# A change to a kernel

A Trainium2 kernel in Tile. Each change is traced through the code before it is run; then its result is given, and at the end why.

## The inputs

From the reference program:

~~~python
D_MODEL = 1024
BATCH = 1
SEQ = 512
DEPTH = 1
CHUNK = 64
D_MIX = D_MODEL
ATTN_HEADS = 8
ATTN_KV_HEADS = 2
HEAD_DIM = 64
ATTN_GROUP = ATTN_HEADS // ATTN_KV_HEADS
WINDOW = 128
WIN_CHUNKS = WINDOW // CHUNK
BAND = (WIN_CHUNKS + 1) * CHUNK
D_ATTN = ATTN_HEADS * HEAD_DIM
D_KV = ATTN_KV_HEADS * HEAD_DIM
POOL_WINDOWS = (2, 4, 8, 16)
POOL_GROUPS = len(POOL_WINDOWS)
D_POOL = D_MIX - D_ATTN
POOL_GROUP_DIM = D_POOL // POOL_GROUPS
D_IN = D_ATTN + 2 * D_KV + D_POOL
REL_BUCKETS = 32
REL_MAX_DIST = 128
PEER_KEYS = 128
PEER_EXPERTS = PEER_KEYS * PEER_KEYS
PEER_HEADS = 8
PEER_TOPK = 16
PEER_QDIM = 256
PEER_HALF = PEER_QDIM // 2
PEER_TOKEN_BLOCK = 128
EPS = 1e-6
NEG_INF = -1e30
DEPTH_2 = 2
GRID_W = 64
CTX_LEN = 256
N_MIXERS = 4
NORM_EPS = 1e-6
ROPE_THETA = 10000.0
BLOCK = 128
NEG_INF_2 = -1e30
DIFF_HEADS = D_MODEL // (2 * HEAD_DIM)
DIFF_V_DIM = 2 * HEAD_DIM
DIFF_QK_WIDTH = 2 * DIFF_HEADS * HEAD_DIM
DIFF_V_WIDTH = DIFF_HEADS * DIFF_V_DIM
def setup_inputs(seed=0):
    out = dict(first_inputs(seed))
    for name, value in second_inputs(seed + 1).items():
        if name != "x":
            out[name + "_2"] = value
    return out
def setup_inputs(seed=0):
    import zlib
    import numpy as np
    out = dict(_drawn_inputs(seed))
    spreads = {}
    factors = {'norm1_g': 4.196,
     'q_norm_g': 8.0,
     'k_norm_g': 8.0,
     'attn_sinks': 8.0,
     'pool_scale': 4.859,
     'norm2_g': 49.881,
     'norm2_2': 10.149,
     'diff_q_norm_2': 8.0,
     'diff_k_norm_2': 8.0,
     'diff_lam_q1_2': 64.0,
     'diff_lam_k1_2': 64.0,
     'diff_lam_q2_2': 200.0,
     'diff_lam_k2_2': 8.0,
     'diff_subln_2': 40.296,
     'rel_bias': 3.129,
     'sc_w_in_2': 3.597,
     'sc_conv_w_2': 3.606,
     'sc_w_out_2': 3.606}
    for name, (base, spread) in spreads.items():
        noise = np.random.default_rng([zlib.crc32(name.encode()), seed]).standard_normal(out[name].shape)
        drawn = base * np.exp(spread * noise) if base else spread * noise
        out[name] = jnp.asarray(drawn.astype(out[name].dtype))
    for name, factor in factors.items():
        out[name] = (out[name] * factor).astype(out[name].dtype)
    return out
~~~

## The kernel

This version passes the check below. Parts that the changes do not touch are left out, as marked.

~~~python
import math
from contextlib import ExitStack, contextmanager
from functools import partial
import numpy as np
import concourse.bass as bass
import concourse.tile as tile
from concourse import mybir
from concourse._compat import with_exitstack
from concourse.masks import make_identity
F32 = mybir.dt.float32
F32R = mybir.dt.float32r
F16 = mybir.dt.float16
U32 = mybir.dt.uint32
I32 = mybir.dt.int32
AF = mybir.ActivationFunctionType
ALU = mybir.AluOpType
AX = mybir.AxisListType
PSUM = bass.MemoryType.PSUM
DRAM = bass.MemoryType.DRAM
P = 128
D = 1024
KT = 8
T = 512
NT = 4
CTX = 256
EPS = 1e-6
NEG = -1e30
LAM_INIT = 0.8 - 0.6 * math.exp(-0.3 * 0)
SQRT_MAX = 1.8446742e19
FF = 2816
FKT = FF // P
TB = 16
NG = 64
HALVES = ((0, 256), (256, T))
ND = T - NG
NB = ND // TB
NACT = 10
NSP = 32
NPRE = 10
NPH = 8
PMB = 4
CROWS = [(0, 1, 16), (1, 2, 8), (2, 3, 5), (3, 4, 4), (4, 5, 3), (5, 8, 2), (8, 16, 1)]
COFF = [0, 16, 24, 29, 33, 36, 38, 40] + list(range(42, 50))
NCAND = 50
GS = 16384.0
VEC = {}
def _vec_layout():
    at = 0
    for name, n in (
        ("norm1_g", 8), ("norm2_g", 8), ("n1_0", 8), ("n1_1", 8), ("n2_0", 8), ("n2_1", 8),
        ("ada_b", 96), ("pool_scale", 4), ("qn", 1), ("kn", 1), ("dqn", 1), ("dkn", 1),
        ("subln", 1), ("conv", 24),
    ):
        VEC[name] = (at, n)
        at += n
    return at
NVEC = _vec_layout()
@with_exitstack
def decoder_kernel(ctx: ExitStack, tc: tile.TileContext, I, out):
    nc = tc.nc
    V, A, G, PE = nc.vector, nc.scalar, nc.gpsimd, nc.tensor
    const = ctx.enter_context(tc.tile_pool(name="const", bufs=1))
    res = ctx.enter_context(tc.tile_pool(name="res", bufs=1))
    wp = ctx.enter_context(tc.tile_pool(name="wp", bufs=4))
    scr = ctx.enter_context(tc.tile_pool(name="scr", bufs=4))
    sm = ctx.enter_context(tc.tile_pool(name="sm", bufs=4))
    mmp = ctx.enter_context(tc.tile_pool(name="mmp", bufs=2, space=PSUM))
    aux = [None, 0]
    drp = ctx.enter_context(tc.tile_pool(name="drp", bufs=1, space=DRAM))
    ident = const.tile([P, P], F32, name="ident")
    make_identity(nc, ident)
    ones = const.tile([P, P], F32, name="ones")
    V.memset(ones, 1.0)
    ident16 = const.tile([P, P], F16, name="ident16")
    V.tensor_copy(ident16, ident)
    mhalf = const.tile([P, 8], F32, name="mhalf")
    V.memset(mhalf, -0.5)
    vec = const.tile([P, NVEC], F32, name="vec")
    nc.sync.dma_start(vec, I["vec"])
    sel = const.tile([P, 8, 16], F32, name="sel")
    nc.gpsimd.dma_start(sel, I["sel"])
    def vc(name, j=0):
        return vec[:, VEC[name][0] + j:VEC[name][0] + j + 1]
    x = res.tile([P, KT, T], F32, name="x")
    for j in range(KT):
        nc.sync.dma_start(x[:, j], I["x"][:, j])
    hi = res.tile([P, KT, T], F32R, name="hi")
    lo = res.tile([P, KT, T], F32R, name="lo")
    acc = res.tile([P, T], F32, name="acc")
    turn = [0]
    def mm_tile(name="mm"):
        turn[0] += 1
        if aux[0] is not None and turn[0] % (aux[1] // 2 + 1):
            return aux[0].tile([P, T], F32, tag="ax", name=name)
        return mmp.tile([P, T], F32, tag="mm", name=name)
    ax_tile = mm_tile
    @contextmanager
    def aux_pool(name, bufs=6):
        with tc.tile_pool(name=name, bufs=bufs, space=PSUM) as p:
            aux[:] = p, bufs
            yield
            aux[0] = None
    def load_w(src, n=8, pool_lo=False):
        raw = wp.tile([P, 8, P], F32, tag="raw", name="raw", bufs=3)
        wh = wp.tile([P, 8, P], F32R, tag="wh", name="wh")
        wl = wp.tile([P, 8, P], F32R, tag="wl", name="wl")
        nc.sync.dma_start(raw[:, :n], src)
        A.activation(wh[:, :n], raw[:, :n], AF.Copy)
        (G if pool_lo else V).tensor_tensor(wl[:, :n], raw[:, :n], wh[:, :n].bitcast(F32), ALU.subtract)
        return wh, wl
    def mm3(ps, w, xh, xl, n=8, n0=0, start=True, stop=True):
        wh, wl = w
        for i in range(n):
            s = start and i == 0
            PE.matmul(ps, wh[:, i], xh(i), start=s, stop=False)
            PE.matmul(ps, wh[:, i], xl(i), start=False, stop=False)
            PE.matmul(ps, wl[:, i], xh(i), start=False, stop=stop and i == n - 1)
    def part3(ps, w, xh, xl, i, c0, c1, first, last):
        wh, wl = w
        PE.matmul(ps, wh[:, i], xh(i)[:, c0:c1], start=first, stop=False)
        PE.matmul(ps, wh[:, i], xl(i)[:, c0:c1], start=False, stop=False)
        PE.matmul(ps, wl[:, i], xh(i)[:, c0:c1], start=False, stop=last)
    def linear(srcs, evac, xh=None, xl=None, N=T, n=8, pool_lo=False, head=None, tail=None, between=None):
        xh = xh or (lambda i: hi[:, i])
        xl = xl or (lambda i: lo[:, i])
        order = list(range(n))
        j0, j1 = 0, len(srcs)
        if head:
            j0 = 4
            ws = [load_w(src, n, pool_lo) for src in srcs[:4]]
            for c0, c1 in head:
                pss = [mm_tile()[:, :c1 - c0] for _ in ws]
                for i in order:
                    for w, ps in zip(ws, pss):
                        part3(ps, w, xh, xl, i, c0, c1, i == order[0], i == order[-1])
                    if between:
                        between()
                for j, ps in enumerate(pss):
                    evac(j, ps, c0, c1)
        if tail:
            j1 -= 4
        for j in range(j0, j1):
            w = load_w(srcs[j], n, pool_lo)
            ps = mm_tile()[:, :N]
            for i in order:
                part3(ps, w, xh, xl, i, 0, N, i == order[0], i == order[-1])
            evac(j, ps, 0, N)
        if tail:
            ranges, then = tail
            ws = [load_w(src, n, pool_lo) for src in srcs[j1:]]
            for c0, c1 in ranges:
                for j, w in enumerate(ws):
                    ps = mm_tile()[:, :c1 - c0]
                    for i in order:
                        part3(ps, w, xh, xl, i, c0, c1, i == order[0], i == order[-1])
                    evac(j1 + j, ps, c0, c1)
                then(c0, c1)
    def split(h, l, src, scale=None):
        if scale is None:
            A.activation(h, src, AF.Copy)
            V.tensor_tensor(l, src, h.bitcast(F32), ALU.subtract)
        else:
            A.activation(h, src, AF.Copy, scale=scale)
            V.scalar_tensor_tensor(l, src, scale, h.bitcast(F32), ALU.mult, ALU.subtract)
    def ss_add(xt, j, c0, c1, a):
        if j == 0:
            A.activation(a[:, c0:c1], xt[:, j, c0:c1], AF.Square)
        else:
            sq = scr.tile([P, T], F32, tag="s2k", name="sq")
            A.activation(sq[:, :c1 - c0], xt[:, j, c0:c1], AF.Square)
            V.tensor_tensor(a[:, c0:c1], a[:, c0:c1], sq[:, :c1 - c0], ALU.add)
    def rpow(dst, src_ap, n, scale, shape=None):
        t = sm.tile([P, 8], F32, tag="rp", name="rp")
        tv = t[:, :n] if shape is None else t[:, :n].rearrange("p (a b) -> p a b", a=shape[0])
        V.tensor_scalar(tv, src_ap, scale, EPS, ALU.mult, ALU.add)
        G.tensor_tensor(dst, t[:, :n], mhalf[:, :n], ALU.pow)
    def head_rstd(dst, rows, nt):
        rw = scr.tile([P, T], F32, tag="s2k", name="rw")
# ... lines 179 to 184 left out
        m = sm.tile([P, 64], F32, tag="hm", name="hm", bufs=2)
        y = sm.tile([P, 64], F32, tag="hy", name="hy", bufs=2)
# ... lines 187 to 192 left out
    def head_rows(dst, r, nt):
        pt = ax_tile("pt")
        for t in range(nt):
            PE.transpose(pt[:16, t * P:(t + 1) * P], r[:, t], ident)
        A.activation(dst[:16, :nt * P], pt[:16, :nt * P], AF.Copy)
    def add_sq(rows, src, j, first, last, c0=0, c1=T):
        sq = scr.tile([P, T], F32, tag="s2k", name="sq")
        A.activation(sq[:, :c1 - c0], src, AF.Square)
        PE.matmul(rows[:16, c0:c1], sel[:, j], sq[:, :c1 - c0], start=first, stop=last)
    def rstd_bc(a, c0, c1):
        n, nt = c1 - c0, (c1 - c0) // P
        ps = mm_tile("ssp")
        for t in range(nt):
            PE.matmul(ps[:, t * P:(t + 1) * P], a[:, c0 + t * P:c0 + (t + 1) * P], ones, start=True, stop=True)
        r = sm.tile([P, 4], F32, tag="r4", name="r4")
        rpow(r[:, :nt], ps[:, :n].rearrange("p (t n) -> p t n", n=P)[:, :, 0], nt, 1.0 / D)
        pb = mm_tile("rbc")
        for t in range(nt):
            PE.matmul(pb[:, t * P:(t + 1) * P], r[:, t:t + 1].to_broadcast([P, P]), ident, start=True, stop=True)
        return pb[:, :n]
    def norm_apply(xt, c0, c1, a, acol, shcol, oh, ol):
        pb = rstd_bc(a, c0, c1)
        for k in range(KT):
            a0 = scr.tile([P, T], F32, tag="s2k", name="a0")[:, :c1 - c0]
            h, l = oh[:, k, c0:c1], ol[:, k, c0:c1]
            V.scalar_tensor_tensor(a0, xt[:, k, c0:c1], acol(k), pb, ALU.mult, ALU.mult)
            if shcol is None:
                split(h, l, a0)
            else:
                A.activation(h, a0, AF.Identity, bias=shcol(k))
                V.scalar_tensor_tensor(l, a0, shcol(k), h.bitcast(F32), ALU.add, ALU.subtract)
    def normer(acol, shcol=None):
        return lambda c0, c1: norm_apply(x, c0, c1, acc, acol, shcol, hi, lo)
    def add_res(gcol=None, ss=True):
        def ev(j, ps, c0, c1):
            if gcol is None:
                V.tensor_tensor(x[:, j, c0:c1], x[:, j, c0:c1], ps, ALU.add)
            else:
                V.scalar_tensor_tensor(x[:, j, c0:c1], ps, gcol(j), x[:, j, c0:c1], ALU.mult, ALU.add)
            if ss:
                ss_add(x, j, c0, c1, acc)
        return ev
# ... lines 235 to 237 left out
    mod = res.tile([P, 2, 48], F32, name="mod")
    cmod = res.tile([P, 16], F32, name="cmod")
    acols = res.tile([P, 5, 8], F32, name="acols")
    with tc.tile_pool(name="mix", bufs=1) as mx:
        bias = mx.tile([P, 8, 256], F32, name="bias")
        nc.gpsimd.dma_start(bias, I["bias"])
        sink = mx.tile([P, 8], F32, name="sink")
        nc.gpsimd.dma_start(sink, I["sinks"].to_broadcast([P, 8]))
        rcnt = mx.tile([P, 4, 16], F32, name="rcnt")
        nc.gpsimd.dma_start(rcnt, I["rcnt"])
        poolw = mx.tile([P, 4, P], F32, name="poolw")
        nc.gpsimd.dma_start(poolw, I["pool_w"])
        q1 = mx.tile([P, 4, T], F32, name="q1")
        k1 = mx.tile([P, T], F32, name="k1")
        vT = mx.tile([P, T], F32, name="vT")
        pch = mx.tile([P, 4, T], F32, name="pch")
        vpad = mx.tile([P, NT, 2, P], F32, name="vpad")
        ah = mx.tile([P, 4, T], F32R, name="ah")
        al = mx.tile([P, 4, T], F32R, name="al")
# ... lines 257 to 259 left out
        rb = mx.tile([P, T], F32, name="rb")
# ... lines 261 to 278 left out
        selT = mx.tile([16, P], F32, name="selT")
        nc.gpsimd.dma_start(selT, I["selT"][:, 4])
        rqk = mx.tile([P, NT, 16], F32, name="rqk")
        head_rstd(rqk, rows1, NT)
        rq8 = mx.tile([P, NT, 8], F32, name="rq8")
        V.tensor_scalar(rq8, rqk[:, :, 0:8], 0.125, None, ALU.mult)
        gqk = mx.tile([P, 1], F32, name="gqk")
        V.tensor_tensor(gqk, vc("qn"), vc("kn"), ALU.mult)
        krow = mx.tile([16, T], F32, name="krow")
        head_rows(krow, rqk, NT)
        kb = ax_tile("kb")
        PE.matmul(kb, selT, krow, start=True, stop=True)
        V.scalar_tensor_tensor(k1, k1, gqk, kb, ALU.mult, ALU.mult)
        auxs.__exit__(None, None, None)
        s2c = tc.tile_pool(name="s2a", bufs=2, space=PSUM)
# ... lines 294 to 296 left out
        for t in range(NT):
            k0 = max(t - 1, 0) * P
            nk = (t + 1) * P - k0
            sb = mx.tile([P, 8, 256], F32, tag="sb", name="sb", bufs=2)
            for ip in range(2):
                ps = s2p.tile([P, 2, 2, 256], F32, tag="s2", name="s")
                for i2 in range(2):
                    for hf in range(2):
                        pr = slice(hf * 64, hf * 64 + 64)
                        PE.matmul(ps[:, hf, i2, :nk], q1[pr, 2 * ip + i2, t * P:(t + 1) * P], k1[pr, k0:k0 + nk],
                                  start=True, stop=True)
                for i2 in range(2):
                    for hf in range(2):
# ... lines 310 to 312 left out
            m = sm.tile([P, 8], F32, tag="m8", name="m8")
            V.tensor_reduce(m, sb[:, :, :nk], AX.X, ALU.max)
            V.tensor_tensor(m, m, sink, ALU.max)
            es = sm.tile([P, 8], F32, tag="es", name="es")
            V.tensor_tensor(es, sink, m, ALU.subtract)
            V.tensor_scalar(m, m, -1.0, None, ALU.mult)
            den = sm.tile([P, 8], F32, tag="den", name="den")
# ... lines 320 to 328 left out
            for s, (hf, kj) in enumerate(steps):
# ... lines 330 to 332 left out
                pT = scr.tile([P, T], F32, tag="s2k", name="pT")
                if s % 2:
                    V.tensor_copy(pT, pt)
                else:
                    A.activation(pT, pt, AF.Copy)
                PE.matmul(po, vpad[:, k0 // P + kj, hf], pT, start=s == 0, stop=s == len(steps) - 1)
            pov = po.rearrange("p (i n) -> p i n", n=P)
            split(ah[:, :, t * P:(t + 1) * P], al[:, :, t * P:(t + 1) * P], pov)
        auxs.__exit__(None, None, None)
        s2c.__exit__(None, None, None)
        auxs = aux_pool("ax3")
        auxs.__enter__()
        linear([I["w_in"][6 + j] for j in range(4)], lambda j, ps, c0, c1: ev_in(6 + j, ps))
        for g in range(4):
            cur = pch[:, g]
            for lv in range(g + 1):
                sh = 1 << lv
                nxt = mx.tile([P, T], F32, tag="pw", name="pw", bufs=2)
# ... lines 351 to 353 left out
            d = mx.tile([P, T], F32, tag="pd", name="pd", bufs=2)
            V.scalar_tensor_tensor(d, cur, 1.0 / (2 << g), pch[:, g], ALU.mult, ALU.subtract)
            V.tensor_tensor(d[:, :16], cur[:, :16], rcnt[:, g], ALU.mult)
            V.tensor_tensor(d[:, :16], d[:, :16], pch[:, g, :16], ALU.subtract)
            ps = mm_tile("pm")
            PE.matmul(ps, poolw[:, g], d, start=True, stop=True)
            split(hi[:, 4 + g], lo[:, 4 + g], ps, vc("pool_scale", g))
        linear([I["w_out"][j] for j in range(KT)], add_res(),
               lambda i: ah[:, i] if i < 4 else hi[:, i], lambda i: al[:, i] if i < 4 else lo[:, i],
               tail=(HALVES, normer(lambda k: vc("norm2_g", k))))
        auxs.__exit__(None, None, None)
    def col(t2, j):
        return t2[:, j:j + 1]
    gdr = drp.tile([NB, P, P, TB], F32, name="gdr")
    adr = drp.tile([NSP, P, ND], F32, name="adr") if NSP else None
    exc = tc.tile_pool(name="ex", bufs=1)
    ex = exc.__enter__()
    if NG:
        h2n = ex.tile([P, D], F32, name="h2n")
        idx = ex.tile([P, NG], I32, name="idx")
        gwt = ex.tile([P, NG], F32, name="gwt")
        dot = ex.tile([P, NG], F32, name="dot")
        gacc = ex.tile([P, D], F32, name="gacc")
        gjk = ex.tile([P, D], F16, name="gjk")
        fold = ex.tile([P, NG], F32, name="fold")
        nc.gpsimd.dma_start(fold, I["fold"])
    xhd = lambda i: hi[:, i, :ND]
    xld = lambda i: lo[:, i, :ND]
    def expert_up(c0, c1, pool_lo=False, spill=False):
        acts = []
        def ev_u(c, ps, *_):
            at = ex.tile([P, ND], F32, tag="act", name="act", bufs=NACT)
            A.activation(at, ps, AF.Gelu)
            if spill:
                nc.scalar.dma_start(adr[c0 + c], at)
            acts.append(at)
        linear([I["peer_u"][c] for c in range(c0, c1)], ev_u, xhd, xld, ND, pool_lo=pool_lo)
        return acts
    rtc = tc.tile_pool(name="rt", bufs=1)
    rt = rtc.__enter__()
    e1T = rt.tile([P, T], F16, name="e1T")
    e2T = rt.tile([P, T], F16, name="e2T")
    ghi = rt.tile([P, T], F16, name="ghi")
    glo = rt.tile([P, T], F16, name="glo")
    with aux_pool("axr"):
        if NG:
            for q in range(2):
                pn = ax_tile("pn")
                for u in range(4):
                    k = 4 * q + u
                    tmp = scr.tile([P, T], F32, tag="s2k", name="tmp")
                    tm = tmp[:, :P].rearrange("p (r t) -> p r t", t=NG)
                    V.tensor_tensor(tm, hi[:, k, ND:].bitcast(F32).unsqueeze(1).to_broadcast([P, P // NG, NG]),
                                    lo[:, k, ND:].bitcast(F32).unsqueeze(1).to_broadcast([P, P // NG, NG]), ALU.add)
                    PE.transpose(pn[:, u * P:(u + 1) * P], tmp[:, :P], ident)
                A.activation(h2n[:, q * T:(q + 1) * T], pn, AF.Copy)
        with tc.tile_pool(name="rs", bufs=1) as rs:
            skT = rs.tile([P, 16, P], F32, name="skT")
            nc.gpsimd.dma_start(skT, I["subkeys"])
            tv = rs.tile([P, NT, 16, 16], F32, name="tv")
            tiu = rs.tile([P, NT, 16, 16], U32, name="tiu")
            def top16(vals, pos, src, w):
                rep = rs.tile([P, P], F32, tag="rep", name="rep", bufs=3)
                V.max(vals[:, 0:8], src)
                V.max_index(pos[:, 0:8], vals[:, 0:8], src)
                V.match_replace(rep[:, :w], vals[:, 0:8], src, -3.0e38)
                V.max(vals[:, 8:16], rep[:, :w])
                V.max_index(pos[:, 8:16], vals[:, 8:16], rep[:, :w])
            def ev_q(j, ps, c0, c1):
                n = c1 - c0
                qt = rs.tile([P, T], F32, tag="qt", name="qt", bufs=2)
                A.activation(qt[:, :n], ps, AF.Copy)
                pss = mm_tile("pss")
                for t in range(n // P):
                    PE.matmul(pss[:, t * P:(t + 1) * P], qt[:, t * P:(t + 1) * P], skT[:, j], start=True, stop=True)
                sc = rs.tile([P, T], F32, tag="sc", name="sc", bufs=3)
                A.activation(sc[:, :n], pss[:, :n], AF.Copy)
                for t in range(n // P):
                    top16(tv[:, c0 // P + t, j], tiu[:, c0 // P + t, j], sc[:, t * P:(t + 1) * P], P)
# ... lines 433 to 436 left out
            cand = rs.tile([P, NT * 8, NCAND], F32, name="cand")
# ... lines 438 to 444 left out
            best = rs.tile([P, NT, 8, 16], F32, name="best")
            pos = rs.tile([P, NT, 8, 16], U32, name="pos")
# ... lines 447 to 449 left out
            bmax = rs.tile([P, NT, 8, 1], F32, name="bmax")
# ... lines 451 to 453 left out
            gsum = rs.tile([P, NT, 8], F32, name="gsum")
            V.tensor_reduce(gsum, best, AX.X, ALU.add)
            V.reciprocal(gsum, gsum)
            gts = rs.tile([P, NT, 16, 8], F32, name="gts")
            V.tensor_tensor(gts.rearrange("p t k h -> p t h k"), best,
                            gsum.unsqueeze(3).to_broadcast([P, NT, 8, 16]), ALU.mult)
            SH = [P, NT, 16, 8]
            pc = rs.tile(SH, F16, name="pc")
            V.tensor_copy(pc.rearrange("p t k h -> p t h k"), pos)
            li = rs.tile([P, 2, 16, NT, 8], F16, name="li")
            for s in range(2):
                V.tensor_copy(li[:, s], tiu.rearrange("p t (h s) k -> p s k t h", s=2)[:, s])
            dl = rs.tile([P, 15, NT, 8], F16, name="dl")
            V.tensor_tensor(dl, li[:, 0, 1:16], li[:, 0, 0:15], ALU.subtract)
            def over_k(ap):
                return ap.unsqueeze(2).to_broadcast(SH)
            e1 = rs.tile(SH, F16, name="e1")
            e2 = rs.tile(SH, F16, name="e2")
            V.tensor_copy(e1, over_k(li[:, 0, 0]))
            for a in range(1, 16):
                msk = rs.tile(SH, F16, tag="msk", name="msk", bufs=2)
                prd = rs.tile(SH, F16, tag="prd", name="prd", bufs=2)
# ... lines 476 to 479 left out
                if a == 1:
                    V.tensor_tensor(e2, pc, msk, ALU.subtract)
                else:
                    V.tensor_tensor(e2, e2, msk, ALU.subtract)
            bb = rs.tile(SH, F16, name="bb")
            V.tensor_copy(bb, e2)
            for b in range(16):
                msk = rs.tile(SH, F16, tag="msk", name="msk", bufs=2)
# ... lines 488 to 490 left out
                else:
                    prd = rs.tile(SH, F16, tag="prd", name="prd", bufs=2)
                    V.tensor_tensor(prd, msk, over_k(li[:, 1, b]), ALU.mult)
                    V.tensor_tensor(e2, e2, prd, ALU.add)
            if NG:
                idf = rs.tile([P, P], F32, name="idf")
                V.scalar_tensor_tensor(idf, e1[:, NT - 1].rearrange("p k h -> p (k h)"), float(P),
                                       e2[:, NT - 1].rearrange("p k h -> p (k h)"), ALU.mult, ALU.add)
                idi = rs.tile([P, P], I32, name="idi")
                V.tensor_copy(idi, idf)
                gl = gts[:, NT - 1].rearrange("p k h -> p (k h)")
                if NG == P:
                    V.tensor_copy(idx, idi)
                    V.tensor_copy(gwt, gl)
                else:
                    V.tensor_copy(idx[64:128], idi[64:128, 64:128])
                    V.tensor_copy(gwt[64:128], gl[64:128, 64:128])
                    nc.gpsimd.dma_start(idx[0:64], idi[64:128, 0:64])
                    nc.gpsimd.dma_start(gwt[0:64], gl[64:128, 0:64])
            for t in range(-(-ND // P)):
                ts = slice(t * P, (t + 1) * P)
                p16 = mmp.tile([P, 2, P], F16, tag="mm", name="p16")
# ... lines 513 to 518 left out
                gsc = rs.tile([P, P], F32, tag="gsc", name="gsc", bufs=2)
# ... lines 520 to 522 left out
        with tc.tile_pool(name="gb", bufs=2) as gb:
            iot = gb.tile([P, P, TB], F16, name="iot", bufs=1)
            G.iota(iot, [[1, P], [0, TB]], base=0, channel_multiplier=0, allow_small_or_imprecise_dtypes=True)
            for b in range(NB):
                bs = slice(b * TB, (b + 1) * TB)
                def bc(tl):
                    return tl[:, bs].unsqueeze(1).to_broadcast([P, P, TB])
                oa = gb.tile([P, P, TB], F16, tag="oa", name="oa")
                ob = gb.tile([P, P, TB], F16, tag="ob", name="ob", bufs=1)
                oh = gb.tile([P, P, TB], F16, tag="oh", name="oh")
                ol = gb.tile([P, P, TB], F16, tag="ol", name="ol")
# ... lines 534 to 537 left out
                gst = gb.tile([P, P, TB], F32, tag="gst", name="gst")
                for t0 in range(0, TB, 4):
                    ps = ax_tile("gps").rearrange("p (u n) -> p u n", u=4)
                    for u in range(4):
                        PE.matmul(ps[:, u], oa[:, :, t0 + u], oh[:, :, t0 + u], start=True, stop=False)
                        PE.matmul(ps[:, u], oa[:, :, t0 + u], ol[:, :, t0 + u], start=False, stop=True)
                    A.activation(gst[:, :, t0:t0 + 4].rearrange("p i t -> p t i"), ps, AF.Copy, scale=1.0 / GS)
                nc.scalar.dma_start(gdr[b], gst)
                if b % 2:
                    expert_up(NPRE + b // 2, NPRE + b // 2 + 1, True, True)
    rtc.__exit__(None, None, None)
    auxs = aux_pool("axe")
    auxs.__enter__()
    expert_up(NPRE + NB // 2, NSP, True, True)
    with tc.tile_pool(name="ev", bufs=1) as ev_:
        cs = ev_.tile([P, 2, D], F32, name="cs")
        nc.gpsimd.dma_start(cs[:, 0], I["c"].to_broadcast([P, D]))
        nc.gpsimd.dma_start(cs[:, 1], I["c_ctx"].to_broadcast([P, D]))
        A.activation(cs, cs, AF.Silu)
        gate = [None]
        def dve_gated(inst):
            if gate[0] is not None:
                tc.add_manual_dep(inst.ins, gate[0].ins.name, mybir.DependencyInfo(
                    mybir.DependencyClass.NoSync, mybir.DependencyReason.DATA), reason="pace")
        def modulation(n):
            l, j = divmod(n, 48)
            aw = ev_.tile([P, D], F32, tag="gu", name="aw", bufs=3)
            nc.gpsimd.dma_start(aw, I["ada_w"][l, j])
            dve_gated(V.tensor_tensor_reduce(gjk, aw, cs[:, 0], 1.0, 0.0, ALU.mult, ALU.add, mod[:, l, j:j + 1]))
            if l == 0 and j < 16:
                V.tensor_tensor_reduce(gjk, aw, cs[:, 1], 1.0, 0.0, ALU.mult, ALU.add, cmod[:, j:j + 1])
        def mods_done():
            ab = vec[:, VEC["ada_b"][0]:VEC["ada_b"][0] + 96].rearrange("p (l n) -> p l n", l=2)
            V.tensor_tensor(mod, mod, ab, ALU.add)
            V.tensor_tensor(cmod, cmod, ab[:, 0, 0:16], ALU.add)
            for n, (m, g) in enumerate(((mod[:, 0, 8:16], "n1_0"), (mod[:, 0, 32:40], "n2_0"),
                                        (mod[:, 1, 8:16], "n1_1"), (mod[:, 1, 32:40], "n2_1"),
                                        (cmod[:, 8:16], "n1_0"))):
                V.scalar_tensor_tensor(acols[:, n], m, 1.0, vec[:, VEC[g][0]:VEC[g][0] + 8], ALU.add, ALU.mult)
        def ev_last(j, ps, c0, c1):
            e1_ = T if c1 == ND else c1
            V.tensor_tensor(x[:, j, c0:c1], x[:, j, c0:c1], ps, ALU.add)
            ss_add(x, j, c0, e1_, acc)
        def norm_l0(c0, c1):
            normer(lambda k: col(acols[:, 0], k), lambda k: col(mod[:, 0], k))(c0, T if c1 == ND else c1)
        def gather(up, s):
            gu = ev_.tile([P, D], F32, tag="gu", name="gu", bufs=3)
            nc.gpsimd.indirect_dma_start(
                out=gu, out_offset=None, in_=I["peer_ur" if up else "peer_vr"],
                in_offset=bass.IndirectOffsetOnAxis(ap=idx[:, s:s + 1], axis=0))
            if up:
                dve_gated(V.tensor_tensor_reduce(gjk, gu, h2n, 1.0, 0.0, ALU.mult, ALU.add, dot[:, s:s + 1]))
            elif s == 0:
                dve_gated(V.tensor_scalar(gacc, gu, dot[:, s:s + 1], None, ALU.mult))
            else:
                dve_gated(V.scalar_tensor_tensor(gacc, gu, dot[:, s:s + 1], gacc, ALU.mult, ALU.add))
        def gates_on():
            A.activation(dot, dot, AF.Gelu)
            V.tensor_tensor(dot, dot, gwt, ALU.mult)
        work = []
        ups, dns, mds = ([partial(gather, True, s) for s in range(NG)], [partial(gather, False, s) for s in range(NG)],
                         [partial(modulation, n) for n in range(96)])
        g0 = NSP // 8
        side = [[] for _ in range(16)]
        for g in range(g0):
            side[g], mds = mds[:8], mds[8:]
        half = len(mds) // 2
        for part, m in ((ups, mds[:half]), (dns, mds[half:])):
            k = max(len(part), len(m))
            for i in range(k):
                work += part[i * len(part) // k:(i + 1) * len(part) // k] + m[i * len(m) // k:(i + 1) * len(m) // k]
            if part is ups:
                work.append(gates_on)
        for i, fn in enumerate(work):
            side[g0 + i * (15 - g0) // len(work)].append(fn)
        for g in range(16):
            gt = ev_.tile([P, NB, 8, TB], F32, tag="gt", name="gt", bufs=1)
            nc.gpsimd.dma_start(
                gt.rearrange("p b i t -> p b (i t)"),
                gdr[:, :, g * 8:(g + 1) * 8, :].rearrange("b p i t -> p b (i t)"))
            if g * 8 >= NSP:
                acts = expert_up(8 * g, 8 * g + 8)
            phs, pls = [], []
            for c in range(8):
                if g * 8 < NSP:
                    at = ex.tile([P, ND], F32, tag="act", name="act", bufs=NACT)
                    nc.sync.dma_start(at, adr[g * 8 + c])
                else:
                    at = acts[c]
                V.tensor_tensor(at.rearrange("p (b t) -> p b t", t=TB), at.rearrange("p (b t) -> p b t", t=TB),
                                gt[:, :, c], ALU.mult)
                ph = ev_.tile([P, ND], F32R, tag="ph", name="ph", bufs=NPH)
                pl = ev_.tile([P, ND], F32R, tag="pl", name="pl", bufs=NPH)
                A.activation(ph, at, AF.Copy)
                gate[0] = V.tensor_tensor(pl, at, ph.bitcast(F32), ALU.subtract)
                phs.append(ph[:, :ND])
                pls.append(pl[:, :ND])
            for fn in side[g]:
                fn()
            if g == 14:
                mods_done()
            if NG and g == 15:
                for j in range(KT):
                    pf = mm_tile("pf")
                    PE.matmul(pf[:, :NG], gacc[:, j * P:(j + 1) * P], fold, start=True, stop=True)
                    V.tensor_tensor(x[:, j, ND:], x[:, j, ND:], pf[:, :NG], ALU.add)
            linear([I["peer_v"][g, j] for j in range(8)], add_res(ss=False) if g < 15 else ev_last,
                   lambda i: phs[i], lambda i: pls[i], ND,
                   tail=None if g < 15 else (((0, 256), (256, ND)), norm_l0))
    auxs.__exit__(None, None, None)
    exc.__exit__(None, None, None)
    with tc.tile_pool(name="da", bufs=1) as da:
        q2 = da.tile([P, 8, T], F32, name="q2")
        k2 = da.tile([P, 8, T + CTX], F32, name="k2")
        vn = da.tile([P, 8, 6, P], F32, name="vn")
        rq = da.tile([P, NT, 16], F32, name="rq")
        nlam = da.tile([P, 1], F32, name="nlam")
        lc = da.tile([P, 4], F32, name="lc")
        with tc.tile_pool(name="dp", bufs=1) as dp:
            lam4 = dp.tile([P, 4, 64], F32, name="lam4")
            nc.gpsimd.dma_start(lam4, I["lam"].to_broadcast([P, 4, 64]))
            lj = dp.tile([P, 64], F32, name="lj")
            le = dp.tile([P, 2], F32, name="le")
# ... lines 661 to 675 left out
            cosT = dp.tile([P, T], F32, name="cosT")
            sinT = dp.tile([P, T], F32, name="sinT")
            rotm = dp.tile([P, P], F32, name="rotm")
            nc.gpsimd.dma_start(cosT, I["cosT"])
            nc.gpsimd.dma_start(sinT, I["sinT"])
            nc.gpsimd.dma_start(rotm, I["rotm"])
            xc = vn.rearrange("p a b c -> p (a b c)")[:, :KT * CTX].rearrange("p (k t) -> p k t", k=KT)
            nc.gpsimd.dma_start(xc, I["ctx"])
            ch = dp.tile([P, KT, CTX], F32R, name="ch")
            cl = dp.tile([P, KT, CTX], F32R, name="cl")
            selT = dp.tile([16, 8, P], F32, name="selT")
            nc.gpsimd.dma_start(selT, I["selT"])
            cacc = dp.tile([P, CTX], F32, name="cacc")
            for j in range(KT):
                ss_add(xc, j, 0, CTX, cacc)
            norm_apply(xc, 0, CTX, cacc, lambda k: col(acols[:, 4], k), lambda k: col(cmod, k), ch, cl)
            def rope(dst, xg, c0=0, c1=T):
                n = c1 - c0
                pr = mm_tile("pr")[:, :n]
                PE.matmul(pr, rotm, xg, start=True, stop=True)
                V.tensor_tensor(dst, xg, cosT[:, c0:c1], ALU.mult)
                t2 = scr.tile([P, T], F32, tag="s2k", name="t2")[:, :n]
                V.tensor_tensor(t2, pr, sinT[:, c0:c1], ALU.mult)
                V.tensor_tensor(dst, dst, t2, ALU.add)
            with aux_pool("ax2"):
                rows = ax_tile("rows")
                def ev_q2(j, ps, c0, c1):
                    add_sq(rows, ps, j, j == 0 and c0 == 0, j == 7, c0, c1)
                    xg = scr.tile([P, T], F32, tag="s2k", name="xg")[:, :c1 - c0]
                    A.activation(xg, ps, AF.Copy, scale=vc("dqn"))
                    rope(q2[:, j, c0:c1], xg, c0, c1)
# ... lines 707 to 709 left out
                krow = dp.tile([16, T + CTX], F32, name="krow")
# ... lines 711 to 713 left out
                for j in range(8):
# ... lines 715 to 720 left out
                    xg = scr.tile([P, T], F32, tag="s2k", name="xg")
# ... lines 722 to 728 left out
                rk = dp.tile([P, 6, 16], F32, name="rk")
# ... lines 730 to 733 left out
                for j in range(8):
# ... lines 735 to 739 left out
                    vt = dp.tile([P, T + CTX], F32, tag="vt", name="vt", bufs=1)
# ... lines 741 to 750 left out
                    for c0, c1 in ((0, T), (T, T + CTX)):
                        pb = ax_tile("pb")
                        PE.matmul(pb[:, :c1 - c0], selT[:, j], krow[:, c0:c1], start=True, stop=True)
                        V.tensor_tensor(k2[:, j, c0:c1], k2[:, j, c0:c1], pb[:, :c1 - c0], ALU.mult)
        NK = T + CTX
        with tc.tile_pool(name="at", bufs=4) as at:
            pend = []
            def later():
                if pend:
                    pend.pop(0)()
            def attn_out(h, aT, th):
                W = 2 * P
                ts = slice(th * W, th * W + W)
                st = {}
                def pv(c0, c1):
                    if c0 == 0:
                        st["po"] = mm_tile("po")
                    for c in range(c0, c1):
                        PE.matmul(st["po"][:, :W], vn[:, h, c], aT[:, c], start=c == 0, stop=c == 5)
                    if c1 == 6:
                        st["oT"] = scr.tile([P, T], F32, tag="s2k", name="oT")
                        A.activation(st["oT"][:, :W], st["po"][:, :W], AF.Copy)
                def norm():
# ... lines 774 to 776 left out
                    sq = scr.tile([P, T], F32, tag="s2k", name="sq")[:, :W]
                    A.activation(sq, pn, AF.Square)
                    ss = sm.tile([P, 2], F32, tag="ss", name="ss")
                    V.tensor_reduce(ss, sq.rearrange("p (t n) -> p t n", n=P), AX.X, ALU.add)
                    msk = sm.tile([P, 2], F32, tag="msk", name="msk")
                    V.tensor_scalar(msk, ss, lc[:, 3:4], 1.0 - LAM_INIT, ALU.is_lt, ALU.mult)
                    r2 = sm.tile([P, 2], F32, tag="r2", name="r2")
# ... lines 784 to 786 left out
                    st["on"] = scr.tile([P, T], F32, tag="s2k", name="on")
                    V.tensor_tensor(st["on"][:, :W].rearrange("p (t n) -> p t n", n=P),
                                    pn.rearrange("p (t n) -> p t n", n=P),
                                    r2.unsqueeze(2).to_broadcast([P, 2, P]), ALU.mult)
                def fin():
                    pq = mm_tile("pq")[:, :W]
                    for t in range(2):
                        PE.transpose(pq[:, t * P:(t + 1) * P], st["on"][:, t * P:(t + 1) * P], ident)
                    split(hi[:, h, ts], lo[:, h, ts], pq, vc("subln"))
                return [partial(pv, 0, 6), norm, fin]
            def scores(h2, t, m, ccs, pms):
                ts = slice(t * P, (t + 1) * P)
                qi = 4 * m + h2
                sps = [s2p.tile([P, 1024], F32, tag="s2", name="sp") for _ in range(2)]
                for c0, c1 in ((0, 512), (512, 768)):
                    for e in range(2):
                        pr = slice(e * 64, e * 64 + 64)
                        PE.matmul(sps[e][:, c0:c1], q2[pr, qi, ts], k2[pr, qi, c0:c1], start=True, stop=True)
                for e in range(2):
                    sp, cc = sps[e], ccs[e]
                    mx_ = sm.tile([P, 1], F32, tag="mx", name="mx")
                    V.tensor_reduce(mx_, sp[:, :NK], AX.X, ALU.min)
                    pm = at.tile([P, NK], F32, tag="pm", name="pm", bufs=PMB)
                    A.activation(pm, sp[:, :NK], AF.Exp, bias=mx_, scale=-1.0, accum_out=cc[:, m:m + 1])
                    pms[e].append(pm)
            def combine(cc, p0, p1_):
                V.reciprocal(cc, cc)
                V.tensor_tensor(cc, cc, lc[:, 0:2], ALU.mult)
                A.activation(p0, p0, AF.Copy, scale=cc[:, 0:1])
                V.scalar_tensor_tensor(p0, p1_, cc[:, 1:2], p0, ALU.mult, ALU.add)
            def turn_over(p0, aT, t):
                ts = slice((t % 2) * P, (t % 2 + 1) * P)
                p1 = mm_tile("p1")
                for c in range(4):
                    PE.transpose(p1[:, c * P:(c + 1) * P], p0[:, c * P:(c + 1) * P], ident)
                p2 = mm_tile("p2")
                for c in range(2):
                    PE.transpose(p2[:, c * P:(c + 1) * P], p0[:, (4 + c) * P:(5 + c) * P], ident)
                A.activation(aT[:, 0:4, ts], p1.rearrange("p (c n) -> p c n", n=P), AF.Copy)
                V.tensor_copy(aT[:, 4:6, ts], p2[:, :CTX].rearrange("p (c n) -> p c n", n=P))
            with tc.tile_pool(name="s2b", bufs=3, space=PSUM) as s2p:
                prev = None
                for u in range(17):
                    cur = None
                    if u < 16:
                        h2, t = divmod(u, 4)
                        if t % 2 == 0:
                            aTs = [at.tile([P, 6, 2 * P], F32, tag="aT", name="aT") for _ in range(2)]
                        cur = (h2, t, [sm.tile([P, 2], F32, tag="cc", name="cc") for _ in range(2)], ([], []), aTs)
                    for m in range(2):
# ... lines 837 to 842 left out
                        later()
                        if prev and prev[1] % 2:
                            pend += attn_out(2 * prev[0] + m, prev[4][m], prev[1] // 2)
                        if u >= 16 or len(pend) > 4:
                            later()
                    prev = cur
            with aux_pool("ax4"):
                linear([I["w_o2"][j] for j in range(8)], add_res(lambda j: col(mod[:, 0], 16 + j)),
                       head=[(0, T)], between=later,
                       tail=(HALVES, normer(lambda k: col(acols[:, 1], k), lambda k: col(mod[:, 0], 24 + k))))
    def ffn(l):
        with tc.tile_pool(name=f"ff{l}", bufs=2) as fp, aux_pool(f"axf{l}"):
            xh, xl = (lambda i: hi[:, i]), (lambda i: lo[:, i])
            k0 = 0
            for gn in (8, 7, 7):
                hid = [[fp.tile([P, T], F32R, tag=n, name=n, bufs=12) for _ in range(gn)] for n in ("ph", "pl")]
                def ev_h(jj, ps, c0, c1, pg=[None]):
                    c, up = divmod(jj, 2)
                    if not up:
                        pg[0] = ps
                        return
                    sg = scr.tile([P, T], F32, tag="s2k", name="sg")[:, :c1 - c0]
                    A.activation(sg, pg[0], AF.Silu)
                    V.tensor_tensor(sg, sg, ps, ALU.mult)
                    split(hid[0][c][:, c0:c1], hid[1][c][:, c0:c1], sg)
                linear([I["w_gu"][l, s * FKT + c] for c in range(k0, k0 + gn) for s in range(2)], ev_h,
                       head=HALVES if k0 == 0 else None)
                last = k0 + gn == FKT
                res_ = add_res(lambda j: col(mod[:, l], 40 + j), ss=last and l == 0)
                def ev_add(j, ps, c0, c1):
                    res_(j, ps, c0, c1)
                    if last and l == 1:
                        nc.sync.dma_start(out[:, j, c0:c1], x[:, j, c0:c1])
                linear([I["w_dn"][l, j, :, k0:k0 + gn] for j in range(8)], ev_add,
                       lambda i: hid[0][i], lambda i: hid[1][i], n=gn,
                       tail=(HALVES, normer(lambda k: col(acols[:, 2], k), lambda k: col(mod[:, 1], k)))
                       if last and l == 0 else None)
                k0 += gn
    ffn(0)
    with tc.tile_pool(name="sc1", bufs=1) as sp1, aux_pool("ax5"):
        ch = sp1.tile([P, KT, T], F32R, name="ch")
        cl = sp1.tile([P, KT, T], F32R, name="cl")
        cgu, gates = {}, {}
        def ev_c(n, ps, c0, c1):
            j, s = divmod(n, 3)
            if s == 0:
                if c0 == 0:
                    cgu[j] = [sp1.tile([P, T], F32, tag=n_, name=n_, bufs=2) for n_ in ("cg", "cu")]
                A.activation(cgu[j][0][:, c0:c1], ps, AF.Copy)
            elif s == 1:
                V.tensor_tensor(cgu[j][1][:, c0:c1], cgu[j][0][:, c0:c1], ps, ALU.mult)
            else:
                gates.setdefault(j, []).append((c0, c1, ps))
                if c1 < T:
                    return
                cv, cu = cgu[j]
                V.tensor_scalar(cv, cu, vc("conv", 8 + j), None, ALU.mult)
                V.scalar_tensor_tensor(cv[:, 1:], cu[:, :T - 1], vc("conv", j), cv[:, 1:], ALU.mult, ALU.add)
                V.scalar_tensor_tensor(cv[:, :T - 1], cu[:, 1:], vc("conv", 16 + j), cv[:, :T - 1], ALU.mult, ALU.add)
                for a, b, pb in gates[j]:
                    V.tensor_tensor(cv[:, a:b], cv[:, a:b], pb, ALU.mult)
                split(ch[:, j], cl[:, j], cv)
        linear([I["sc_in"][s * 8 + j] for j in range(8) for s in (1, 2, 0)], ev_c, head=HALVES)
        linear([I["sc_out"][j] for j in range(8)], add_res(lambda j: col(mod[:, 1], 16 + j)),
               lambda i: ch[:, i], lambda i: cl[:, i],
               tail=(HALVES, normer(lambda k: col(acols[:, 3], k), lambda k: col(mod[:, 1], 24 + k))))
    ffn(1)
def _lay(w):
    k, n = w.shape
    return np.ascontiguousarray(w.reshape(k // P, P, n // P, P).transpose(2, 1, 0, 3))
def _cols(v):
    return v.reshape(-1, P).T
def _bucket(rel):
    nb, me = 16, 8
    n = np.abs(rel)
    nf = np.maximum(n, 1).astype(np.float32)
    large = me + (np.log(nf / np.float32(me)) / np.float32(math.log(128 / me)) * np.float32(nb - me)).astype(np.int32)
    large = np.minimum(large, nb - 1)
    return np.where(rel > 0, nb, 0) + np.where(n < me, n, large)
def _arrays(i):
    f = np.float32
# ... lines 924 to 952 left out
    a["c_ctx"] = i["c_ctx_2"].reshape(1, D)
    a["ada_w"] = i["ada_w_2"].transpose(0, 2, 1).reshape(2, 48, P, D)
    a["lam"] = np.stack([i["diff_lam_q1_2"][0], i["diff_lam_k1_2"][0], i["diff_lam_q2_2"][0], i["diff_lam_k2_2"][0]])[None]
    qkv = i["diff_w_qkv_2"][0]
# ... lines 957 to 975 left out
    parts = {
# ... lines 977 to 980 left out
        "qn": np.tile(i["q_norm_g"][0], 2)[:, None], "kn": np.tile(i["k_norm_g"][0], 2)[:, None],
        "dqn": np.tile(i["diff_q_norm_2"][0], 2)[:, None], "dkn": np.tile(i["diff_k_norm_2"][0], 2)[:, None],
# ... lines 983 to 986 left out
def kernel(**inputs):
# ... lines 988 to 991 left out
    aps = {
        k: nc.dram_tensor(f"in_{k}", v.shape, mybir.dt.from_np(v.dtype), kind="ExternalInput").ap()
        for k, v in arrays.items()
    }
    out = nc.dram_tensor("out_y", (P, KT, T), F32, kind="ExternalOutput").ap()
# ... lines 997 to 1002 left out
~~~

## The check

Each version is built for the chip and then run in the instruction-level simulator with its race detector on. The run must end, and the outputs must be finite and agree with the reference within bounds. A version can fail by a data race, a semaphore race, a deadlock, NaN or inf, wrong values, a read of memory that it has not written, or a refusal by the build. The simulator fills memory that was never written with NaN and refuses most reads of bytes that still belong to an earlier tile. Tile gives a tile its slot at its first write; tiles of one tag take their slots in the order in which the code first writes them, while other ready work may be reordered; a deadlock over slots is found when the kernel is built. The race detector takes semaphore waits and drains, with what follows from them, as order. Queue order serves between TensorE's matmuls and transposes, except in the row-tile case below; on another engine it does not order a compute instruction's write after an earlier compute instruction's read, whatever the distance. It also counts as data races, when nothing orders them, two engines on one PSUM bank and 32-partition quadrant, reads included; two matmuls from different row tiles of one tiling mode into one bank and quadrant; and two Pool instructions in which different Q7 cores both read or both write the same 16 partitions, the cores being counted from each operand's start partition. A wait on an engine's compute instruction covers its earlier compute instructions. Most reads of SBUF or PSUM bytes last written under another tensor's name are refused, padding included.

## Change 1, to the kernel above

~~~diff
--- before.py
+++ after.py
@@ -35,8 +35,10 @@
 ND = T - NG
 NB = ND // TB
 NACT = 10
-NSP = 32
-NPRE = 10
+NSP = 48
+NPRE = 18
+NDUR = 26
+NMS = 2
 NPH = 8
 PMB = 4
 CROWS = [(0, 1, 16), (1, 2, 8), (2, 3, 5), (3, 4, 4), (4, 5, 3), (5, 8, 2), (8, 16, 1)]
@@ -364,6 +366,37 @@
         auxs.__exit__(None, None, None)
     def col(t2, j):
         return t2[:, j:j + 1]
+    def mod_tile(l, j, pool, cs, junk, tag):
+        aw = pool.tile([P, D], F32, tag=tag, name="aw", bufs=3)
+        nc.gpsimd.dma_start(aw, I["ada_w"][l, j])
+        inst = V.tensor_tensor_reduce(junk, aw, cs[:, 0], 1.0, 0.0, ALU.mult, ALU.add, mod[:, l, j:j + 1])
+        if l == 0 and j < 16:
+            V.tensor_tensor_reduce(junk, aw, cs[:, 1], 1.0, 0.0, ALU.mult, ALU.add, cmod[:, j:j + 1])
+        return inst
+    def mods_done(l, j0, j1, gains=()):
+        at = VEC["ada_b"][0] + 48 * l
+        V.tensor_tensor(mod[:, l, j0:j1], mod[:, l, j0:j1], vec[:, at + j0:at + j1], ALU.add)
+        for n, src, g in gains:
+            V.scalar_tensor_tensor(acols[:, n], src, 1.0, vec[:, VEC[g][0]:VEC[g][0] + 8], ALU.add, ALU.mult)
+    @contextmanager
+    def mod_work(pool, tiles):
+        cs = pool.tile([P, 1, D], F32, name="csw")
+        nc.gpsimd.dma_start(cs[:, 0], I["c"].to_broadcast([P, D]))
+        A.activation(cs, cs, AF.Silu)
+        junk = pool.tile([P, D], F16, name="junk")
+        todo = list(tiles)
+        def step(k):
+            while todo and k > 0:
+                t = todo.pop(0)
+                if callable(t):
+                    t()
+                else:
+                    mod_tile(*t, pool, cs, junk, "aw")
+                    k -= 1
+            while todo and callable(todo[0]):
+                todo.pop(0)()
+        yield step
+        step(len(todo))
     gdr = drp.tile([NB, P, P, TB], F32, name="gdr")
     adr = drp.tile([NSP, P, ND], F32, name="adr") if NSP else None
     exc = tc.tile_pool(name="ex", bufs=1)
@@ -543,12 +576,11 @@
                         PE.matmul(ps[:, u], oa[:, :, t0 + u], ol[:, :, t0 + u], start=False, stop=True)
                     A.activation(gst[:, :, t0:t0 + 4].rearrange("p i t -> p t i"), ps, AF.Copy, scale=1.0 / GS)
                 nc.scalar.dma_start(gdr[b], gst)
-                if b % 2:
-                    expert_up(NPRE + b // 2, NPRE + b // 2 + 1, True, True)
+                expert_up(NPRE + b * NDUR // NB, NPRE + (b + 1) * NDUR // NB, True, True)
     rtc.__exit__(None, None, None)
     auxs = aux_pool("axe")
     auxs.__enter__()
-    expert_up(NPRE + NB // 2, NSP, True, True)
+    expert_up(NPRE + NDUR, NSP, True, True)
     with tc.tile_pool(name="ev", bufs=1) as ev_:
         cs = ev_.tile([P, 2, D], F32, name="cs")
         nc.gpsimd.dma_start(cs[:, 0], I["c"].to_broadcast([P, D]))
@@ -560,20 +592,7 @@
                 tc.add_manual_dep(inst.ins, gate[0].ins.name, mybir.DependencyInfo(
                     mybir.DependencyClass.NoSync, mybir.DependencyReason.DATA), reason="pace")
         def modulation(n):
-            l, j = divmod(n, 48)
-            aw = ev_.tile([P, D], F32, tag="gu", name="aw", bufs=3)
-            nc.gpsimd.dma_start(aw, I["ada_w"][l, j])
-            dve_gated(V.tensor_tensor_reduce(gjk, aw, cs[:, 0], 1.0, 0.0, ALU.mult, ALU.add, mod[:, l, j:j + 1]))
-            if l == 0 and j < 16:
-                V.tensor_tensor_reduce(gjk, aw, cs[:, 1], 1.0, 0.0, ALU.mult, ALU.add, cmod[:, j:j + 1])
-        def mods_done():
-            ab = vec[:, VEC["ada_b"][0]:VEC["ada_b"][0] + 96].rearrange("p (l n) -> p l n", l=2)
-            V.tensor_tensor(mod, mod, ab, ALU.add)
-            V.tensor_tensor(cmod, cmod, ab[:, 0, 0:16], ALU.add)
-            for n, (m, g) in enumerate(((mod[:, 0, 8:16], "n1_0"), (mod[:, 0, 32:40], "n2_0"),
-                                        (mod[:, 1, 8:16], "n1_1"), (mod[:, 1, 32:40], "n2_1"),
-                                        (cmod[:, 8:16], "n1_0"))):
-                V.scalar_tensor_tensor(acols[:, n], m, 1.0, vec[:, VEC[g][0]:VEC[g][0] + 8], ALU.add, ALU.mult)
+            dve_gated(mod_tile(0, n, ev_, cs, gjk, "gu"))
         def ev_last(j, ps, c0, c1):
             e1_ = T if c1 == ND else c1
             V.tensor_tensor(x[:, j, c0:c1], x[:, j, c0:c1], ps, ALU.add)
@@ -596,11 +615,11 @@
             V.tensor_tensor(dot, dot, gwt, ALU.mult)
         work = []
         ups, dns, mds = ([partial(gather, True, s) for s in range(NG)], [partial(gather, False, s) for s in range(NG)],
-                         [partial(modulation, n) for n in range(96)])
+                         [partial(modulation, n) for n in range(40)])
         g0 = NSP // 8
         side = [[] for _ in range(16)]
         for g in range(g0):
-            side[g], mds = mds[:8], mds[8:]
+            side[g], mds = mds[:NMS], mds[NMS:]
         half = len(mds) // 2
         for part, m in ((ups, mds[:half]), (dns, mds[half:])):
             k = max(len(part), len(m))
@@ -635,7 +654,9 @@
             for fn in side[g]:
                 fn()
             if g == 14:
-                mods_done()
+                V.tensor_tensor(cmod, cmod, vec[:, VEC["ada_b"][0]:VEC["ada_b"][0] + 16], ALU.add)
+                mods_done(0, 0, 40, ((0, mod[:, 0, 8:16], "n1_0"), (1, mod[:, 0, 32:40], "n2_0"),
+                                     (4, cmod[:, 8:16], "n1_0")))
             if NG and g == 15:
                 for j in range(KT):
                     pf = mm_tile("pf")
@@ -806,7 +827,8 @@
                     sp, cc = sps[e], ccs[e]
                     mx_ = sm.tile([P, 1], F32, tag="mx", name="mx")
                     V.tensor_reduce(mx_, sp[:, :NK], AX.X, ALU.min)
-                    pm = at.tile([P, NK], F32, tag="pm", name="pm", bufs=PMB)
+                    pm = (wp.tile([P, NK], F32, tag="wl", name="pm") if m else
+                          at.tile([P, NK], F32, tag="pm", name="pm", bufs=PMB))
                     A.activation(pm, sp[:, :NK], AF.Exp, bias=mx_, scale=-1.0, accum_out=cc[:, m:m + 1])
                     pms[e].append(pm)
             def combine(cc, p0, p1_):
@@ -851,7 +873,14 @@
                        head=[(0, T)], between=later,
                        tail=(HALVES, normer(lambda k: col(acols[:, 1], k), lambda k: col(mod[:, 0], 24 + k))))
     def ffn(l):
-        with tc.tile_pool(name=f"ff{l}", bufs=2) as fp, aux_pool(f"axf{l}"):
+        if l == 0:
+            tiles = [(0, j) for j in range(40, 48)] + [lambda: mods_done(0, 40, 48)]
+            tiles += [(1, j) for j in range(24)] + [
+                lambda: mods_done(1, 0, 24, ((2, mod[:, 1, 8:16], "n1_1"),))]
+        else:
+            tiles = [(1, j) for j in range(40, 48)] + [lambda: mods_done(1, 40, 48)]
+        with (tc.tile_pool(name=f"ff{l}", bufs=2) as fp, tc.tile_pool(name=f"fa{l}", bufs=1) as ap_,
+              mod_work(ap_, tiles) as mod_step, aux_pool(f"axf{l}")):
             xh, xl = (lambda i: hi[:, i]), (lambda i: lo[:, i])
             k0 = 0
             for gn in (8, 7, 7):
@@ -865,6 +894,8 @@
                     A.activation(sg, pg[0], AF.Silu)
                     V.tensor_tensor(sg, sg, ps, ALU.mult)
                     split(hid[0][c][:, c0:c1], hid[1][c][:, c0:c1], sg)
+                    if c1 == T:
+                        mod_step(2)
                 linear([I["w_gu"][l, s * FKT + c] for c in range(k0, k0 + gn) for s in range(2)], ev_h,
                        head=HALVES if k0 == 0 else None)
                 last = k0 + gn == FKT
@@ -879,7 +910,8 @@
                        if last and l == 0 else None)
                 k0 += gn
     ffn(0)
-    with tc.tile_pool(name="sc1", bufs=1) as sp1, aux_pool("ax5"):
+    mod_tiles = [(1, j) for j in range(24, 40)] + [lambda: mods_done(1, 24, 40, ((3, mod[:, 1, 32:40], "n2_1"),))]
+    with tc.tile_pool(name="sc1", bufs=1) as sp1, mod_work(sp1, mod_tiles) as mod_step, aux_pool("ax5"):
         ch = sp1.tile([P, KT, T], F32R, name="ch")
         cl = sp1.tile([P, KT, T], F32R, name="cl")
         cgu, gates = {}, {}
@@ -902,6 +934,7 @@
                 for a, b, pb in gates[j]:
                     V.tensor_tensor(cv[:, a:b], cv[:, a:b], pb, ALU.mult)
                 split(ch[:, j], cl[:, j], cv)
+                mod_step(2)
         linear([I["sc_in"][s * 8 + j] for j in range(8) for s in (1, 2, 0)], ev_c, head=HALVES)
         linear([I["sc_out"][j] for j in range(8)], add_res(lambda j: col(mod[:, 1], 16 + j)),
                lambda i: ch[:, i], lambda i: cl[:, i],
~~~

### Trace

**Step 1. The diff, hunk by hunk.**
- Constants: `NSP` goes from 32 to 48 and `NPRE` from 10 to 18; `NDUR = 26` and `NMS = 2` are new.
- Helpers: `mod_tile`, `mods_done(l, j0, j1, gains)` and `mod_work` are new. They touch `mod`, `cmod`, `acols`, new tiles `csw`, `junk` and tag `aw` with three buffers.
- Routing loop: one `expert_up` range per `b`, then `expert_up(NPRE + NDUR, NSP, ...)`. Touches tag `act`, DRAM tile `adr` and the weight tags.
- `modulation` calls `mod_tile(0, n, ev_, cs, gjk, "gu")`; 40 columns instead of 96; `NMS` per early group.
- At `g == 14`: `cmod` bias, then `mods_done(0, 0, 40, ...)`.
- `scores`: for `m == 1`, `pm` moves to pool `wp`, tag `wl`.
- `ffn` and the convolution block: `mod_work` contexts, with `mod_step(2)` called in `ev_h` and `ev_c`.

**Step 2. Does every spilled chunk get written exactly once before it is read?**
`NB = (512-64)/16 = 28`. At b=0 the range is 18 + 0 to 18 + 26//28 = 18, which is empty. `linear([])` then has `j0, j1 = 0, 0` and does nothing. At b=1 it is 18 to 18 + 52//28 = 19. At b=14, 18 + 13 to 18 + 390//28 = 31. At b=27, 18 + 702//28 = 43 to 44. The ranges abut, so 18..43 are covered, and the following call covers 44..47.
The call for chunks 0 to `NPRE` is not printed (lines 433 to 436 are a candidate), so its form is unknown. The printed loop reads `adr[g * 8 + c]` from chunk 0, and `adr` has `NSP` rows, so index 47 is in bounds. Nothing printed shows a gap.

**Step 3. Can `act` run out of its ten slots?**
A spilled tile is released after its DMA. For g < 6 each `at` is loaded and consumed within one `c` trip. For g = 6 to 15, `expert_up(8 * g, 8 * g + 8)` holds eight. The previous group's eight are read last by `gate[0] = V.tensor_tensor(pl, at, ...)`, earlier in the code. Code order is feasible with ten slots, so no cycle arises.

**Step 4. Is the side work complete at its consumers?**
`g0 = 6`. Groups 0..5 take two each, columns 0..11. The remaining 28 split 14 and 14. `work` has 64 + 14 + 1 + 64 + 14 = 157 entries. Slots run from 6 + 0 to 6 + 156*9//157 = 14. `gates_on` follows all 64 ups, and the first down gather follows it. All columns 0..39 are therefore issued by `side[14]`, ahead of the `g == 14` bias lines. All of `cmod` comes from n = 0..15. `gacc` is finished before its fold at g = 15.

**Step 5. Does moving `dve_gated` outside change the dependency into a cycle?**
`mod_tile` returns `inst`, the first reduction. The manual edge is added after the optional `cmod` reduction is traced, but it points from `inst` back to an earlier `pl` instruction. Scheduling happens later, at context exit. All edges point backwards in the code, so this closes.

**Step 6. Are indices and biases right?**
`at = VEC["ada_b"][0] + 48 * l` matches the removed `(l n)` view with 48 columns per layer. `acols` keeps its numbering: 0 from `mod[:, 0, 8:16]`, 1 from `mod[:, 0, 32:40]`, 4 from `cmod[:, 8:16]`, then 2 and 3 from layer 1. Each column is biased once: 0..39 at g 14, 40..47 in `ffn(0)`, layer 1's 0..23 in `ffn(0)`, 24..39 in the convolution, 40..47 in `ffn(1)`.

**Step 7. Is a late column read before it is written?**
In `ffn(0)`, group 0 has eight hidden chunks. The head covers j = 0..3; in the second half (c1 = 512) j = 1 and j = 3 call `mod_step(2)`, and six further chunks call it, giving eight steps or 16 tiles. After the fourth step, tiles (0,40)..(0,47) are popped, and the trailing `while todo and callable(todo[0])` runs `mods_done(0, 40, 48)`. The first reader, `col(mod[:, l], 40 + j)`, is in the `w_dn` call afterwards.
Layer 1 needs 24 more. Fifteen steps are done after group 1, so 30 of 32 tiles; group 2's first step takes the last two and runs the gain. The `acols[:, 2]` normalisation belongs to group 2's `w_dn` tail, later.
In the convolution, the gate columns 16..23 are already complete. Eight `ev_c` completions take 16 tiles, and `acols[:, 3]` is formed before `sc_out`. In `ffn(1)` four steps finish 40..47 before its first `w_dn`. The printed tail of `ev_c` shows the call after `split`.

**Step 8. Does `mod_work` read unwritten data?**
`cs` has one row, fully written by DMA before Silu. `cs[:, 1]` is touched only when `l == 0 and j < 16`; listed layer-0 tiles start at 40. `junk` is written only. `aw` is written whole as [128, 1024]. The operands are SBUF tiles starting at partition 0, and Tile supplies the waits for `junk` rewriting and `mod` updates. On exit `step(0)` has nothing to do, and `mod_work` closes before its pool.

**Step 9. Is there space?**
The added tiles take 4 + 2 + 12 = 18 KiB per partition. In `ffn`, `ph` and `pl` take 48 KiB. `x`, `hi`, `lo` take 48 KiB, `wp` 12 + 16 + 16 = 44 KiB, `scr`'s tag 8 KiB. That is far below the roughly 208 KiB usable that the Trainium skill's SBUF page gives. The convolution pool is 32 + 8 + 18 KiB. No PSUM is added.

**Step 10. Can `pm` in `wl` deadlock or expose another tile's bytes?**
`pm` is [128, 768] F32, 3072 bytes, in a 4096-byte slot. The Exp activation writes all `NK = 768` columns, and `combine` reads that tile. Each u creates two with m = 1. Trip u=0 takes two slots; at u=1 two more, and even if the earlier pair still waits for `combine` that is four in all, which fits. Lines 837 to 842 are left out, but `prev = cur` keeps one older trip. Tag `pm` likewise holds two plus two.
Could weight loads interleave? `w_o2` is loaded after u = 16 in code, so its `wl` tiles follow every `pm` in tag order. They wait for `combine`, which needs no weight. The `between=later` closures use `vn`, `aT` and PSUM, not `wl`. Earlier `wl` tiles have their matmul readers before the attention loop. So the slot waits form no cycle.

**Step 11. Forecast.**
No fault follows from the printed lines. The riskiest new access is the `wl` reuse for `pm`; it closes on the full Exp write and on at most two live pairs in four slots. The second is late modulation, closed by the trailing callable loop in `step`. The residual doubt is the unseen caller of `NPRE`. The version is expected to pass.

Verdict before the run: it passes the check (chance of passing: 89 in 100).

### Result

The version passed the check.

## Why change 1 passed

A near version was refused by the build:

~~~text
ValueError: Not enough space for pool "at" with 45 kb per partition, max_allocated=0 in MemoryType.SB. There was 36.1875 kb per partition left
  Pool allocated at kernel.py:756
  line 998, in kernel: decoder_kernel(tc, aps, out)
~~~

From that version to this one (the hunks that bear on the fault; 9 others are left out):

~~~diff
--- before.py
+++ after.py
@@ -36,8 +36,10 @@
 NB = ND // TB
 NACT = 10
-NSP = 32
-NPRE = 10
+NSP = 48
+NPRE = 18
+NDUR = 26
+NMS = 2
 NPH = 8
-PMB = 7
+PMB = 4
 CROWS = [(0, 1, 16), (1, 2, 8), (2, 3, 5), (3, 4, 4), (4, 5, 3), (5, 8, 2), (8, 16, 1)]
 COFF = [0, 16, 24, 29, 33, 36, 38, 40] + list(range(42, 50))
@@ -807,5 +828,6 @@
                     mx_ = sm.tile([P, 1], F32, tag="mx", name="mx")
                     V.tensor_reduce(mx_, sp[:, :NK], AX.X, ALU.min)
-                    pm = at.tile([P, NK], F32, tag="pm", name="pm", bufs=PMB)
+                    pm = (wp.tile([P, NK], F32, tag="wl", name="pm") if m else
+                          at.tile([P, NK], F32, tag="pm", name="pm", bufs=PMB))
                     A.activation(pm, sp[:, :NK], AF.Exp, bias=mx_, scale=-1.0, accum_out=cc[:, m:m + 1])
                     pms[e].append(pm)
~~~

The place that the message names is space for pool `at`, opened inside `da`. Tag `aT` is four [128, 6, 256] F32 tiles, 4 × 6 KiB = 24 KiB per partition. Tag `pm` is `PMB` × 768 × 4 bytes, 3 KiB each. With `PMB = 4` that is 12 KiB, 36 KiB in all, against 36.1875 KiB left: 192 bytes spare.

The near version has `PMB = 7`: 21 + 24 = 45 KiB, exactly the "45 kb" of the message, so the build refused it. The build's capacity rule comes from that message; the sums come from the code.

This change adds nothing live when `at` opens: `mod_work` tiles belong to the later `ffn` and `sc1` pools, and `adr` is DRAM. It gains slots for the second map by `wp.tile([P, NK], F32, tag="wl", name="pm") if m`. That costs no space: 3 KiB fits the 4 KiB `wl` slot already paid for. `PMB = 4` also stands in the kernel before the change and protected it there.

The borrowed slots are safe as printed: Exp writes all 768 columns, and `w_o2` weights reach `wl` after every `pm` in code order. The late `mod` columns are finished by `step`'s trailing callable loop before their readers.

On a chip. No chip run of this version is shown, and a pass in the simulator leaves that open.

The trace in hindsight. The forecast was right. Steps 7 and 10 decided it: the modulation counts (15 steps take 30 of 32 tiles, group 2 finishes them; the convolution takes 16) and the `wl` reuse both hold on recount.



Step 9 summed the `ffn` pools, which have ample room, but never the pool `at`, where 192 bytes are spare. Step 2 left open the caller that writes chunks below `NPRE`, and step 10 rested partly on the left-out lines between `scores` and `later`; the passing run settles both for this build and simulator.

To carry over. When a change wants more buffers for a tile, multiply slot bytes by `bufs` for each tag of its pool and compare with what is left there; borrowing an idle tag of equal or larger slot adds no bytes, but its next users' order must then be traced.
